# A change to a kernel

A Trainium2 kernel in Tile. Each change is traced through the code before it is run; then its result is given, and at the end why.

## The inputs

From the reference program:

~~~python
D_MODEL = 1024
BATCH = 1
SEQ = 2048
DEPTH = 1
D_INNER = D_MODEL
HEAD_DIM = 64
N_HEADS = D_INNER // HEAD_DIM
N_MIXERS = 2
GRID_W = 64
NA_ROWS = 8
NA_COLS = 16
NA_QBLOCK = 16
NA_KBLOCK = NA_QBLOCK + NA_COLS
DIL_PAIRS = ((128, 1), (512, 4), (2048, 16))
N_DIL_GROUPS = len(DIL_PAIRS)
RMS_EPS = 1e-6
NEG_INF = -1e30
kernel_name = "hybrid_natten_dilated_encoder"
_drawn_inputs = setup_inputs
def setup_inputs(seed: int = 0) -> dict:
    key = jax.random.key(seed)
    ks = jax.random.split(key, 10)
    f32 = jnp.float32
    n_in_a = 4 * D_INNER
    n_in_b = (3 * N_DIL_GROUPS + 1) * D_INNER
    return {
        "x": jax.random.normal(ks[0], (BATCH, SEQ, D_MODEL), f32),
        "norm_0": 1.0 + 0.02 * jax.random.normal(ks[1], (D_MODEL,), f32),
        "w_in_0": jax.random.normal(ks[2], (D_MODEL, n_in_a), f32) * D_MODEL ** -0.5,
        "rpb_0": 0.02 * jax.random.normal(ks[3], (N_HEADS, 2 * NA_ROWS - 1, 2 * NA_COLS - 1), f32),
        "w_out_0": jax.random.normal(ks[4], (D_INNER, D_MODEL), f32) * D_INNER ** -0.5,
        "norm_1": 1.0 + 0.02 * jax.random.normal(ks[5], (D_MODEL,), f32),
        "w_in_1": jax.random.normal(ks[6], (D_MODEL, n_in_b), f32) * D_MODEL ** -0.5,
        "w_out_1": jax.random.normal(ks[7], (D_INNER, D_MODEL), f32) * D_INNER ** -0.5,
        "norm_f": 1.0 + 0.02 * jax.random.normal(ks[8], (D_MODEL,), f32),
    }
def setup_inputs(seed=0):
    import zlib
    import numpy as np
    out = dict(_drawn_inputs(seed))
    spreads = {}
    factors = {'norm_0': 8.0, 'rpb_0': 24.106, 'norm_f': 8.985}
    for name, (base, spread) in spreads.items():
        noise = np.random.default_rng([zlib.crc32(name.encode()), seed]).standard_normal(out[name].shape)
        drawn = base * np.exp(spread * noise) if base else spread * noise
        out[name] = __import__('jax').numpy.asarray(drawn.astype(out[name].dtype))
    for name, factor in factors.items():
        out[name] = (out[name] * factor).astype(out[name].dtype)
    return out
~~~

## The kernel

This version passes the check below. Parts that the changes do not touch are left out, as marked.

~~~python
from contextlib import ExitStack
import numpy as np
import concourse.bass as bass
import concourse.tile as tile
from concourse import mybir
from concourse._compat import with_exitstack
from concourse.masks import make_identity
F32 = mybir.dt.float32
F32R = mybir.dt.float32r
BF16 = mybir.dt.bfloat16
I32 = mybir.dt.int32
AF = mybir.ActivationFunctionType
OP = mybir.AluOpType
# ... lines 14 to 16 left out
ROWS, GW, KH, KW = 32, 64, 8, 16
# ... lines 18 to 27 left out
TAB_N = [(k1 - k0) * 24 for _, k0, k1 in TABLES]
# ... lines 29 to 31 left out
def bias_tables(rpb):
    out = []
    for q0, r0, r1 in TABLES:
        for C in (0, 1):
# ... lines 36 to 40 left out
            cs = np.clip(qc - KW // 2, 0, GW - KW)
            ok = (kr >= rs) & (kr < rs + KH) & (kc >= cs) & (kc < cs + KW)
# ... lines 43 to 48 left out
def build(ctx, tc, x, xr, xt, wg, tab, w_out, n0, nf, out):
# ... lines 50 to 57 left out
    wod = {f: dram.tile([128, 4, 2, 512], F32, name=f"wod{f}") for f in ("T1", "T2", "T3", "T4")}
# ... lines 59 to 61 left out
    one = ctx.enter_context(tc.tile_pool(name="one", bufs=1))
# ... lines 63 to 65 left out
    kp = pool("kp", 2)
    qp = pool("qp", 2)
    vp = pool("vp", 2)
    vhalf = []
    def vh(shape, dt, nm):
# ... lines 71 to 73 left out
        return vhalf.pop(0)
    sp = pool("sp", 2)
# ... lines 76 to 78 left out
    emp = pool("emp", 2)
# ... lines 80 to 85 left out
    ev = pool("ev", 8)
    rbp = pool("rbp", 3)
    tiny = ctx.enter_context(tc.tile_pool(name="tiny", bufs=6))
# ... lines 89 to 91 left out
    z = ev([128, 512], BF16, "z")
    nc.vector.memset(z, 0.0)
    zp = bank(512, "zp")
    for _ in range(8):
        nc.tensor.matmul(zp, z[:, :128], z, start=True, stop=True)
    ident = one.tile([128, 128], F32, name="ident")
    make_identity(nc, ident)
    ones = one.tile([128, 128], F32, name="ones")
    nc.vector.memset(ones, 1.0)
    onesr = one.tile([128, 128], F32R, name="onesr")
    rt = one.tile([128, 16], F32, name="rt")
    rth = one.tile([128, 8], F32, name="rth")
    g0 = one.tile([128, NK], F32, name="g0")
    accs = [one.tile([128, 512], F32, name=f"acc{i}") for i in range(2)]
    nc.scalar.dma_start(g0, n0)
    def rsqrt(y, m, n):
        h = tiny.tile([128, 8], I32, name="h")[:, :n]
        a = tiny.tile([128, 8], F32, name="a")[:, :n]
        nc.vector.tensor_scalar(h, m.bitcast(I32), 1, None, op0=OP.arith_shift_right)
        nc.vector.tensor_scalar(y.bitcast(I32), h, -1, 0x5F3759DF, op0=OP.mult, op1=OP.add)
        for _ in range(3):
            nc.vector.tensor_tensor(a, y, y, OP.mult)
            nc.vector.scalar_tensor_tensor(a, a, -0.5, m, op0=OP.mult, op1=OP.mult)
            nc.vector.scalar_tensor_tensor(y, a, 1.5, y, op0=OP.add, op1=OP.mult)
    hh, hl = {}, {}
    rb = {}
    raws, wh, wl, asked_at = {}, {}, {}, {}
    woh, wol = {}, {}
    def load_item(it):
        kind, a, b = it
        t = raws[it] = raw([128, 512], F32, "raw")
        asked_at[it] = now()
        if kind == "w":
            nc.sync.dma_start(t, wg[a[0], :, 512 * b:512 * b + 512])
        else:
            nc.sync.dma_start(t, w_out[a * 128:(a + 1) * 128, b * 512:(b + 1) * 512])
    def use_item(it):
        kind, a, b = it
        state["event"] = clock[0]
        t = raws.pop(it)
        if kind == "w":
            t = t.rearrange("p (k c) -> p k c", c=256)
            if a[0] == WV[0]:
                wh[b], wl[b] = wp([128, 2, 512], F32R, "wh"), wp([128, 2, 512], F32R, "wl")
            o = (a[0] - WV[0]) * 256
            split_to(wh[b][:, :, o:o + 256], wl[b][:, :, o:o + 256], t, None)
        else:
            h, l = xs([128, 512], F32R, "woh"), xs([128, 512], F32R, "wol")
            woh[a, b], wol[a, b] = h, l
            nc.scalar.activation(h, t, AF.Copy)
            nc.vector.tensor_tensor(l, t, h.bitcast(F32), OP.subtract)
    rows = {}
    def square(t, half, tile_):
        c = t // 4
        if c not in rows:
            rows[c] = tiny.tile([128, 8], F32, name="ss")
        i = 2 * (t % 4) + half
        nc.scalar.activation(tile_, tile_, AF.Square, accum_out=rows[c][:, i:i + 1])
    def stats(c):
        ss = rows.pop(c)
        m = tiny.tile([128, 8], F32, name="m")[:, :4]
        nc.vector.tensor_tensor(m, ss[:, 0:8:2], ss[:, 1:8:2], OP.add)
        nc.vector.tensor_scalar(m, m, 1.0 / D, EPS, op0=OP.mult, op1=OP.add)
        rsqrt(rt[:, 4 * c:4 * c + 4], m, 4)
        if c < 2:
            nc.vector.tensor_scalar(rth[:, 4 * c:4 * c + 4], rt[:, 4 * c:4 * c + 4], 0.5, None, op0=OP.mult)
    dgs = {}
    def diagonal(c):
        dg = ev([128, 512], F32, "dg")
        for i in range(4):
            nc.vector.tensor_scalar(dg[:, i * 128:(i + 1) * 128], ident, rt[:, 4 * c + i:4 * c + i + 1], None,
                                    op0=OP.mult)
        dgs[c] = h, l = ev([128, 512], F32R, "dgh"), ev([128, 512], F32R, "dgl")
        nc.scalar.activation(h, dg, AF.Copy)
        nc.vector.tensor_tensor(l, dg, h.bitcast(F32), OP.subtract)
    def spread_rstd(c):
        p = bank(512, "prb")
        h, l = dgs.pop(c)
        nc.tensor.matmul(p, onesr, h, start=True, stop=False)
        nc.tensor.matmul(p, onesr, l, start=False, stop=True)
        rb[c] = rbp([128, 512], F32, "rb")
        if c < 2:
            nc.scalar.activation(lay("k", rb[c]), of("k", p), AF.Copy)
        else:
            nc.scalar.activation(rb[c], p, AF.Copy)
    def reorder_rstd(c):
        t = rbp([128, 512], F32, "rb")
        nc.scalar.activation(t.rearrange("p (s r c) -> p s r c", r=8, c=8),
                             rb[c].rearrange("p (r s c) -> p s r c", s=8, c=8), AF.Copy)
# ... lines 181 to 198 left out
    def consume(n, asked=False, turn=False):
        for _ in range(n):
# ... lines 201 to 225 left out
    def due(n):
        clock[0] += n
        while later and later[0][0] <= clock[0]:
            later.pop(0)[2]()
    written = set()
    def must(*keys):
        assert all(k in written for k in keys), keys
        for n in range(len(later) - 1, -1, -1):
            if later[n][1] in keys:
                for _ in range(n + 1):
                    later.pop(0)[2]()
                break
    def evac(kind, hp, c, p, then):
        tmp = ev([128, 512], F32, "tmp")
        nc.vector.tensor_tensor(lay(kind, tmp), of(kind, p), lay(kind, rb[c]), OP.mult)
        then.append(lambda: give(kind, hp, c, tmp))
    def give(kind, hp, c, t, bank_=False):
        while sum(e[1][0] in "kqg" for e in later) > 1:
            later.pop(0)[2]()
        s = slice(c * 512, c * 512 + 512)
        written.add((kind, hp, c))
        to, at = (lambda o: lay(kind, o), of(kind, t)) if bank_ else (lambda o: o, t)
        if kind == "g":
            sg = ev([128, 512], F32, "sg")
            nc.scalar.activation(to(sg), at, AF.Tanh, scale=0.5)
            nc.vector.scalar_tensor_tensor(to(sg), to(sg), 1.0, at, op0=OP.add, op1=OP.mult)
            store(("g", hp, c), 12, lambda: nc.sync.dma_start(sgd[hp][:, s], sg))
            return
        if bank_:
            t = ev([128, 512], F32, kind)
            nc.scalar.activation(to(t), at, AF.Copy)
        store((kind, hp, c), 12, lambda: nc.sync.dma_start((qd if kind == "q" else kd)[hp][:, s], t))
    def evac_v(u, t, p):
        v = ev([128, 512], F32, "v")
        nc.scalar.activation(v, p, AF.Copy, scale=rth[:, t:t + 1] if t < 8 else 0.5)
        dst = vd[u].rearrange("h n d -> n h d")[t * 128:t * 128 + 128]
        written.add(("v", u, t))
        store(("v", u, t), 8, lambda: nc.sync.dma_start(dst, v.rearrange("p (h d) -> p h d", h=4)))
    order7 = (1, 6, 2, 7, 5, 4, 3)
    uses = {1: ("A11", "B11"), 2: ("A12", "B21"), 3: ("S4", "B22"), 4: ("A22", "T4"),
            5: ("S1", "T1"), 6: ("S2", "T2"), 7: ("S3", "T3")}
    quarter = {"A11": 0, "A12": 1, "A21": 2, "A22": 3}
    def seven_products(us, c0, X1, also):
        seq = [(n, P) for n in range(len(us)) for P in order7]
        last = len(us) - 1
        A, F, B, U = {}, {}, {}, {}
# ... lines 272 to 277 left out
        def form(n, P):
            src = A[n, uses[P][0]]
            F[n, P] = t = wp([128, 2, 512], F32R, "f")
            split_to(t[:, 0], t[:, 1], src, HD ** -0.5 if us[n][0] == "q" else None)
        def sum_(n, f):
            a, b, o = {"S1": ("A21", "A22", OP.add), "S2": ("S1", "A11", OP.subtract),
                       "S3": ("A11", "A21", OP.subtract), "S4": ("A12", "S2", OP.subtract)}[f]
            A[n, f] = xp([128, 512], F32, "s") if f in ("S1", "S2") else A[n, {"S3": "A21", "S4": "A12"}[f]]
            nc.vector.tensor_tensor(A[n, f], A[n, a], A[n, b], o)
        def product(n, P):
            if P in (1, 6, 5):
                B[n, P] = bank(512, "pp")
                for Q in {1: (2,), 6: (7, 4), 5: (3,)}[P]:
                    B[n, Q] = B[n, P]
            x, t = X1[uses[P][1]], F.pop((n, P))
            for k in range(4):
                c = slice(k * 128, k * 128 + 128)
                for m in range(3):
                    nc.tensor.matmul(B[n, P], t[:, int(m == 2), c], x[k][int(m == 1)],
# ... lines 297 to 299 left out
        def keep(n):
            kind = us[n][0]
            U[n, 1] = ep([128, 512], F32, "p1")
            nc.scalar.activation(lay(kind, U[n, 1]), of(kind, B[n, 1]), AF.Copy)
        def add(n, i, P):
            kind = us[n][0]
            U[n, i] = xp([128, 512], F32, "u")
            nc.vector.tensor_tensor(lay(kind, U[n, i]), of(kind, B[n, P]), lay(kind, U[n, 1]), OP.add)
        def out_(n, a, c, P, u, then):
            kind, j = us[n]
            tmp = ev([128, 512], F32, "tmp")
            nc.vector.tensor_tensor(lay(kind, tmp), of(kind, B[n, P]), lay(kind, u), OP.add)
            if c0 == 0:
                nc.gpsimd.tensor_tensor(tmp, tmp, rb[c], OP.mult)
            then.append(lambda: give(kind, 2 * j + a, c, tmp))
        def ahead(i, lead=6):
            n, j = divmod(i, 7)
            if j == 5 and n + 2 <= last:
                for f in ("A21", "A22", "A11"):
                    load_w(n + 2, f)
            if j == 0 and n + 1 <= last:
                load_w(n + 1, "A12")
# ... lines 322 to 324 left out
            f = {0: "S1", 1: "S2", 2: "S3", 4: "S4"}.get(j)
            if f and n + 1 <= last:
                sum_(n + 1, f)
        def run():
            then = []
            for i, (n, P) in enumerate(seq):
# ... lines 331 to 335 left out
                elif P == 6:
                    add(n, "2", 6)
                elif P == 2:
                    if c0 == 0:
                        evac(kind, 2 * j, c0, B[n, 2], then)
                    else:
                        then.append(lambda kind=kind, j=j, p=B[n, 2]: give(kind, 2 * j, c0, p, True))
                elif P == 7:
                    add(n, "3", 7)
                elif P == 5:
                    out_(n, 1, c0 + 1, 5, U[n, "3"], then)
                elif P == 4:
                    out_(n, 1, c0, 4, U[n, 1], then)
                elif P == 3:
                    out_(n, 0, c0 + 1, 3, U[n, "2"], then)
                for f in now:
                    f()
                ahead(i)
# ... lines 354 to 356 left out
        return ahead, run
    def gain(f, k):
        r = 4 * (int(f[1]) - 1) + k
        return g0[:, r:r + 1]
    def load_x(c0, f, k, to, cols=slice(0, 512)):
        r, c = int(f[1]) - 1, int(f[2]) - 1 + c0
        nc.sync.dma_start(to[:, cols], xt[(4 * r + k) * 128:(4 * r + k + 1) * 128, c * 512 + cols.start:c * 512 + cols.stop])
    def normed(f, c, k, t):
        nc.vector.scalar_tensor_tensor(t, t, gain(f, k), rb[c], op0=OP.mult, op1=OP.mult)
    def split_to(h, l, t, scale):
        if scale is None:
            nc.scalar.activation(h, t, AF.Copy)
            nc.vector.tensor_tensor(l, t, h.bitcast(F32), OP.subtract)
        else:
            nc.scalar.activation(h, t, AF.Copy, scale=scale)
            nc.vector.scalar_tensor_tensor(l, t, scale, h.bitcast(F32), op0=OP.mult, op1=OP.subtract)
# ... lines 373 to 379 left out
    def split_v(u, a, b, ks=(0, 1), by=None, fresh=True):
        t = VR[u, a, b].rearrange("p (k c) -> p k c", c=256)
        if ks[0] == 0 and (a == 0 if by is None else a == 1) and fresh:
            W[u, b] = wp([128, 2, 512], F32R, "wh"), wp([128, 2, 512], F32R, "wl")
        s, k = slice(a * 256, a * 256 + 256), slice(ks[0], ks[-1] + 1)
        h, l = W[u, b][0][:, k, s], W[u, b][1][:, k, s]
        if by is None:
            nc.scalar.activation(h, t[:, k], AF.Copy)
        else:
            by.tensor_copy(h, t[:, k])
        nc.vector.tensor_tensor(l, t[:, k], h.bitcast(F32), OP.subtract)
        if (a, ks[-1]) == (1, 1):
# ... lines 392 to 394 left out
    def values_of(X1, u, ts, ks):
        for t in ts:
            if ks[0] == 0:
                ps[t] = bank(512, "pv")
        for k in ks:
            x = X1["B%d%d" % (k // 4 + 1, ts[0] // 4 % 2 + 1)][k % 4]
            h, l = W[u, k // 2][0][:, k % 2], W[u, k // 2][1][:, k % 2]
            for m, (a, b) in enumerate(((x[0], h), (x[0], l), (x[1], h))):
# ... lines 403 to 406 left out
    def fours(p, n, dt):
        t = p([128, n * 512], dt, "four")
        return [t[:, i * 512:i * 512 + 512] for i in range(n)]
    def places_of(slots):
        for a in slots:
            yield from fours(*a, F32R) if isinstance(a, tuple) else [a]
    RW = {}
    def weights_ahead(k, i):
        b = RW.setdefault(k, {})
        if i == 0:
            t = mkp([128, 3, 512], F32, "raww")
            b.update(zip(("B11", "B12", "B21", "B22"), [t[:, j] for j in range(3)] + [lp([128, 512], F32, "raww")]))
# ... lines 419 to 421 left out
        if 3 <= i <= 6:
            to, x_, y_, o = (("B22", "B22", "B12", OP.subtract), ("B12", "B12", "B11", OP.subtract),
                             ("B11", "B11", "B22", OP.add), ("B21", "B21", "B11", OP.subtract))[i - 3]
            nc.vector.tensor_tensor(b[to], b[x_], b[y_], o)
        if 7 <= i <= 10:
            f, t = (("T2", b["B11"]), ("T3", b["B22"]), ("T1", b["B12"]), ("T4", b["B21"]))[i - 7]
            h, l = ev([128, 512], F32R, "wh"), t.bitcast(F32R)
            split_to(h, l, t, None)
            for m, v in enumerate((h, l)):
                written.add(("wo", k, f, m))
# ... lines 432 to 435 left out
    def stage_one():
        us = [("k", j) for j in range(4)] + [(k, j) for j in range(4) for k in "qg"]
        for u, a, b in ((0, a, b) for b in range(4) for a in range(2)):
            VR[u, a, b] = xs([128, 512], F32, "raw")
        for a, b in ((a, b) for b in range(3) for a in range(2)):
            VR[1, a, b] = raw([128, 512], F32, "raw")
        VR[1, 0, 3], VR[1, 1, 3] = accs
        X1 = {f: [(xs([128, 512], F32R, "h"), xs([128, 512], F32R, "l")) for _ in range(4)]
              for f in ("B11", "B21", "B22")}
        spot = mkp([128, 3, 512], F32, "spot")
        land = {f: [p([128, 512], F32, "land") for _ in range(4)] for f, p in (("x22", xp), ("x11", vh))}
        land["x12"] = fours(kp, 2, F32)
# ... lines 448 to 459 stand in the diff
            split_to(*X1[f][k], t, scale and gain(scale, k))
        rows_in = {}
        def load_rows(*hs):
            for t, j in hs:
                rows_in[t, j] = row_at.pop(0)
                nc.sync.dma_start(rows_in[t, j], xr[t * 128:t * 128 + 128, 512 * j:512 * j + 512])
        def square_rows(*hs):
            for t, j in hs:
                row_at.append(rows_in.pop((t, j)))
                square(t, j, row_at[-1])
        def also(n, i):
            m = n + len(us) - 1
            if (m, i) == (4, 0):
                reorder_rstd(0)
                reorder_rstd(1)
            if m < 8 and i == 2:
                more_rows[m] = xp([128, 512], F32, "row"), xp([128, 512], F32, "row")
                for j in range(2):
                    nc.sync.dma_start(more_rows[m][j], xr[(8 + m) * 128:(9 + m) * 128, 512 * j:512 * j + 512])
            if m < 8 and i == 6:
                for j, t in enumerate(more_rows.pop(m)):
                    square(8 + m, j, t)
                if m in (3, 7):
                    stats(2 + m // 4)
            if (n, i) == (-3, 1):
                diagonal(2)
            if (n, i) == (-3, 3):
                spread_rstd(2)
            if (n, i) == (-3, 5):
                spot2 = mkp([128, 3, 512], F32, "spot")
                L2["x11"] = [spot2[:, k] for k in range(3)] + [lp([128, 512], F32, "land")]
                for k in range(4):
                    load_x(2, "x11", k, L2["x11"][k])
            if (n, i) == (-2, 2):
                L2["x21"] = [xp([128, 512], F32, "land") for _ in range(4)]
                for k in range(4):
                    load_x(2, "x21", k, L2["x21"][k])
# ... lines 497 to 499 left out
            if (n, i) == (-3, 4):
                diagonal(3)
            if n == 0:
                if i == 0:
                    for a, b in ((0, 0), (1, 0), (0, 1)):
                        load_v0(0, a, b)
                    X2["B11"] = [(xs([128, 512], F32R, "h"), xs([128, 512], F32R, "l")) for _ in range(4)]
                    for k in (0, 1):
                        split_to(*X2["B11"][k], L2["x11"][k], None)
                elif i == 1:
                    for a, b in ((1, 1), (0, 2), (1, 2)):
                        load_v0(0, a, b)
                    for k in (2, 3):
                        split_to(*X2["B11"][k], L2["x11"][k], None)
                    split_v(0, 0, 0)
                    split_v(0, 1, 0)
                elif i == 2:
                    X2["B21"] = [(xs([128, 512], F32R, "h"), xs([128, 512], F32R, "l")) for _ in range(4)]
                    split_v(0, 0, 1)
                elif i == 3:
                    split_v(0, 1, 1)
                    L2["x12"] = [vh([128, 512], F32, "land") for _ in range(4)]
                    for k in range(4):
                        load_x(2, "x12", k, L2["x12"][k])
                    for a in range(2):
                        load_v0(0, a, 3)
                elif i in (4, 5):
                    for k in (0, 1) if i == 4 else (2, 3):
                        split_to(*X2["B21"][k], L2["x21"][k], None)
# ... lines 529 to 531 left out
        norms = {(-2, 3): ("x11", 0), (-2, 5): ("x11", 1), (-1, 0): ("x11", 2), (-1, 1): ("x11", 3),
                 (-1, 3): ("x21", 0), (-1, 4): ("x21", 1), (-1, 5): ("x21", 2), (-1, 6): ("x21", 3)}
        ahead, run = seven_products(us, 0, X1, also)
        parts_ = slice(0, 256), slice(256, 512)
        load_v0(0, 0, 0, cols=parts_[0], by=nc.scalar)
        load_x(0, "x11", 0, land["x11"][0], parts_[0])
        nc.scalar.activation(onesr, ones, AF.Copy)
        load_v0(0, 1, 0, cols=parts_[0])
        load_x(0, "x11", 0, land["x11"][0], parts_[1])
        load_v0(0, 0, 0, cols=parts_[1])
        load_v0(0, 1, 0, cols=parts_[1])
        load("x11", 1)
        for b in (1, 2, 3):
            for j in range(2):
                for a in range(2):
                    if b == 1:
                        load_v0(0, a, b, cols=parts_[j])
                    elif j == 0:
                        load_v0(0, a, b)
                load("x%d1" % (b // 2 + 1), (2 * b + j) % 4)
        for b in range(2):
# ... lines 553 to 573 stand in the diff
            if as_[0] == 0:
                WV_[f, b] = wp([128, 2, 512], F32R, "wh"), wp([128, 2, 512], F32R, "wl")
            for a in as_:
# ... lines 577 to 583 stand in the diff
        def products_v(P, ts, ks):
            f = uses[P][0]
            for t in ts:
                if P == bank_of[P] and ks[0] == 0:
                    B[P, t] = bank(512, "pv")
                for k in ks:
                    x = X1[uses[P][1]][k]
                    h, l = (w[:, k % 2] for w in WV_[f, k // 2])
                    for m, (a, b) in enumerate(((x[0], h), (x[0], l), (x[1], h))):
                        while plan and plan[0][0] <= step[0]:
                            plan.pop(0)[1]()
                        nc.tensor.matmul(B[bank_of[P], t], a[:, t * 128:t * 128 + 128], b,
                                         start=P == bank_of[P] and k == 0 and m == 0, stop=k == 3 and m == 2,
                                         skip_group_check=True)
                        due(1)
                        step[0] += 1
        def send_v(u, t, v):
            dst = vd[u].rearrange("h n d -> n h d")[t * 128:t * 128 + 128]
            written.add(("v", u, t))
            store(("v", u, t), 8, lambda: nc.sync.dma_start(dst, v.rearrange("p (h d) -> p h d", h=4)))
        def scaled(u, t, v):
            nc.scalar.activation(v, v, AF.Copy, scale=rth[:, t:t + 1])
            send_v(u, t, v)
        def keep_v(t):
            U[1, t] = xp([128, 512], F32, "u")
            nc.scalar.activation(U[1, t], B[1, t], AF.Copy)
# ... lines 610 to 713 stand in the diff
                for h in range(2):
                    for a in ((1, 0) if h == 0 else ()):
                        t = raw_v("A11", a, 0).rearrange("p (k c) -> p k c", c=256)
                        s = slice(a * 256, a * 256 + 256)
                        hi, lo = (w[:, :1, s] for w in WV_["A11", 0])
                        if a:
                            nc.vector.tensor_copy(hi, t[:, :1])
                        else:
                            split_to(*(t_[:, parts_[h]] for t_ in X1["B11"][0]), land["x11"][0][:, parts_[h]], gain("x11", 0))
                            nc.scalar.activation(hi, t[:, :1], AF.Copy)
                        nc.vector.tensor_tensor(lo, t[:, :1], hi.bitcast(F32), OP.subtract)
                    if h:
                        split_to(*(t_[:, parts_[h]] for t_ in X1["B11"][0]), land["x11"][0][:, parts_[h]], gain("x11", 0))
                    products_v(1, (2 * h, 2 * h + 1), (0,))
                continue
            for a in range(2):
                t = raw_v("A11", a, 0).rearrange("p (k c) -> p k c", c=256)
                s = slice(a * 256, a * 256 + 256)
# ... lines 732 to 745 stand in the diff
        run()
    def stage_two():
        x12, x11, x21 = L2["x12"], L2["x11"], L2["x21"]
        x22 = [xp([128, 512], F32, "land") for _ in range(4)]
        sixth = sixths()
        for k in range(4):
            load_x(2, "x22", k, x22[k])
        slots = {"T2": places_of([(emp, 4)] + [(kp, 2)] * 2),
                 "T3": places_of([(sp, 1)] * 2 + sixth),
                 "T4": places_of([(vh, 1)] * 4 + [(emp, 4)])}
        def also(n, i):
            if then:
                then.pop(0)()
            if -10 <= n < -2:
                weights_ahead(*divmod(7 * (n + 10) + i, 14))
            if (n, i) == (-1, 5):
                again = mkp([128, 3, 512], F32, "again")
                L2["x12"] = [again[:, k] for k in range(3)] + [lp([128, 512], F32, "again")]
                for k in range(4):
                    load_x(2, "x12", k, L2["x12"][k])
            if n == 0:
                if i == 0:
# ... lines 768 to 770 left out
                    for k in range(4):
                        normed("x12", 3, k, L2["x12"][k])
                if i in (1, 2, 3):
                    consume(1)
                if i == 4:
                    consume(1)
                    X2["B12"] = [(xs([128, 512], F32R, "h"), xs([128, 512], F32R, "l")) for _ in range(4)]
                if i in (4, 5):
                    for k in (0, 1) if i == 4 else (2, 3):
                        split_to(*X2["B12"][k], L2["x12"][k], None)
                if i in (5, 6):
                    consume(2)
        ahead, run = seven_products(units_two, 2, X2, also)
# ... lines 784 to 790 left out
        def block(f, x, *ks):
            def g():
                if f not in X2:
                    X2[f] = [(xs([128, 512], F32R, "h"), xs([128, 512], F32R, "l")) for _ in range(4)]
                for k in ks:
                    normed(f, 3, k, x[k])
                    split_to(*X2[f][k], x[k], None)
# ... lines 798 to 802 left out
        def v(u, *ts):
            return lambda: [evac_v(u, t, ps[t]) for t in ts]
        def t123(*ks):
            def g():
                for k in ks:
                    a, b, c = x11[k], x12[k], x22[k]
                    e = nc.gpsimd if k == 3 else nc.vector
                    e.tensor_tensor(c, c, b, OP.subtract)
                    e.tensor_tensor(b, b, a, OP.subtract)
                    e.tensor_tensor(a, a, c, OP.add)
            return g
        def t4(*ks):
            def g():
                for k in ks:
                    nc.gpsimd.tensor_tensor(x21[k], x21[k], x11[k], OP.subtract)
            return g
        def form(f, x, *ks):
            def g():
                for k in ks:
                    h, l = next(slots[f]), next(slots[f])
                    X2.setdefault(f, []).append((h, l))
                    split_to(h, l, x[k], None)
            return g
        def t1(*ks):
            def g():
                for k in ks:
                    split_to(*X2["B12"][k], x12[k], None)
                X2["T1"] = X2["B12"]
            return g
        pair(0, (8, 9), both(w(0, 3), lambda: spread_rstd(3)), block("B12", x12, 0, 1), block("B12", x12, 2, 3),
             block("B22", x22, 0, 1))
        pair(0, (10, 11), both(v(0, 8, 9), block("B22", x22, 2, 3)), both(t123(0), t123(3)), t123(1), t123(2))
        pair(0, (12, 13), v(0, 10, 11), form("T3", x22, 0, 1), both(form("T3", x22, 2, 3), lambda: ahead(-9, -1)),
             form("T2", x11, 0, 1))
        pair(0, (14, 15), both(v(0, 12, 13), form("T2", x11, 2, 3), lambda: ahead(-8, -1)), lambda: ahead(-7, -1),
             both(lambda: ahead(-6, -1), lambda: ahead(-5), t1(0, 1)), both(lambda: ahead(-4), lambda: ahead(-3), lambda: ahead(-2)))
        ahead(-1)
        then = [both(v(0, 14, 15), t1(2, 3)), both(t4(0, 1, 2, 3), form("T4", x21, 0)), form("T4", x21, 1, 2), form("T4", x21, 3)]
        run()
        for k in range(NK):
            for c in (2, 3):
                hh[k, c], hl[k, c] = X2["B%d%d" % (k // 4 + 1, c - 1)][k % 4]
    def values_left():
        for t in range(8, 16):
# ... lines 847 to 852 left out
            for k in range(NK):
# ... lines 854 to 860 left out
                for m, (x_, w_) in enumerate(((hh[k, c], h), (hh[k, c], l), (hl[k, c], h))):
# ... lines 862 to 864 left out
            evac_v(1, t, p)
# ... lines 866 to 874 left out
    def load_k(p, T):
        r0, r1 = KEY_ROWS[T]
        must(*[("k", p, c) for c in range(r0 // 8, (r1 + 7) // 8)])
        def keys():
            KT[p, T] = t = kp([128, 1024], F32, "kt")
# ... lines 880 to 887 left out
    def load_q(p, T):
        must(("q", p, T))
        def queries():
            QT[p, T] = t = qp([128, 512], F32, "qt")
            nc.sync.dma_start(t, qd[p][:, T * 512:T * 512 + 512])
        return queries
    def load_v(p, T):
        r0, r1 = KEY_ROWS[T]
        must(*[("v", p // 4, t) for t in range(r0 // 2, (r1 + 1) // 2)])
        rows = vd[p // 4][p % 4].rearrange("(k s) d -> k s d", s=8)[8 * r0:8 * r1]
        VT[p, T] = t = vp([128, 1024], F32, "vt").rearrange("p (s d) -> p s d", s=8)
        nc.sync.dma_start(t[:8 * (r1 - r0)], rows)
    def load_sg(p, T):
        must(("g", p, T))
        SG[p, T] = sp([128, 512], F32, "sgt")
        nc.sync.dma_start(SG[p, T], sgd[p][:, T * 512:T * 512 + 512])
    def load_tab(p, T):
        def table():
# ... lines 906 to 908 left out
            t = emp([128, 1824], F32, "em")[:, :w]
# ... lines 910 to 932 left out
    def scores(i, between=None):
        p, T, cs = pairs[i]
        kt, qt = KT[p, T], QT[p, T]
        got = []
        for C in cs:
# ... lines 938 to 941 left out
            for h, b in enumerate(FOURS[C % 2]):
# ... lines 943 to 950 left out
        ST[i] = st = tiny.tile([128, 12], F32, name="st")
        for j, (C, pst) in enumerate(got):
            X[i, C], XF[i, C] = zip(*[room(T, C, s) for s in range(2)])
            for s in range(2):
                o = 2 * j + s
                ps, em = (v.rearrange("p (s k) -> p s k", s=3) for v in (pst[s], EM[p, T, HALF_TABLE[T][C // 2], C % 2, s]))
                nc.vector.tensor_tensor_reduce(X[i, C][s], ps, em, -1.0, 1e38, OP.add, OP.min, st[:, o:o + 1])
            if between and j == 0:
                between()
            for s in range(2):
                o = 2 * j + s
                nc.scalar.activation(X[i, C][s], X[i, C][s], AF.Exp, bias=st[:, o:o + 1], scale=-1.0,
                                     accum_out=st[:, 4 + o:5 + o])
    def normalise(i):
        st = ST.pop(i)
        nc.vector.reciprocal(st[:, 8:12], st[:, 4:8])
        for j, C in enumerate(pairs[i][2]):
            for s in range(2):
                o = 8 + 2 * j + s
                if i % 2 and j:
                    nc.scalar.activation(X[i, C][s], X[i, C][s], AF.Copy, scale=st[:, o:o + 1])
                else:
                    nc.gpsimd.tensor_scalar(X[i, C][s], X[i, C][s], st[:, o:o + 1], 1.0, op0=OP.mult, op1=OP.mult)
    def turns(m):
# ... lines 975 to 977 left out
        to = t.rearrange("p (s j h c q) -> p s j h c q", s=2, j=3, c=4, h=2)
        for j in range(3):
            b = [bank(512, f"ph{h}") for h in range(2)]
            at = [x.rearrange("p (s c q) -> p s c q", s=2, c=4) for x in b]
            cs = [[c for c in range(4) if 0 <= 4 * h + c - 1 + j < 8] for h in range(2)]
# ... lines 983 to 989 left out
            for h in range(2):
                c = slice(cs[h][0], cs[h][-1] + 1)
                (nc.vector.tensor_copy if h else lambda o, i_: nc.scalar.activation(o, i_, AF.Copy))(
                    to[:k, :, 2 - j, h, c], at[h][:k, :, c])
    def values(m):
# ... lines 995 to 997 left out
        vt = VT.pop((p, T))
        t = PT.pop(m).rearrange("p (s b q) -> p s b q", s=2, q=64)
        for C in range(4):
            X.pop((2 * m + C // 2, C))
            XF.pop((2 * m + C // 2, C))
# ... lines 1003 to 1009 left out
        og = ev([128, 512], F32, "og")
        nc.vector.tensor_tensor(og, o, SG.pop((p, T)), OP.mult)
        def keep():
            nc.sync.dma_start(ogd[T][:, :, slot(T, p)], og.rearrange("p (i q) -> p i q", i=4))
            written.add(("og", p, T))
            stored_at[p, T] = clock[0]
        def direct():
            t = lp([128, 512], F32R, "last")
            LAST[T] = h, l = t[:, :256], t[:, 256:]
            nc.scalar.activation(h, og[:, :256], AF.Copy)
            nc.vector.tensor_tensor(l, og[:, :256], h.bitcast(F32), OP.subtract)
# ... lines 1021 to 1024 left out
    def late_loads():
        for j in range(2):
            nc.sync.dma_start(accs[j], bass.AP(tensor=nf.tensor, offset=nf.offset + 512 * j,
                                               ap=[[0, 128], [1, 512]]))
            store(("nf", j), 40, lambda j=j: nc.scalar.activation(accs[j], accs[j], AF.Copy, scale=(0.5 * D) ** 0.5))
        late["nf"] = accs
    RES, G, Y = {}, {}, {}
    tiles = S // 256
# ... lines 1033 to 1040 left out
    def load_og(n):
        T, i = divmod(n, 4)
        must(*[("og", p, T) for p in range(NP) if slot(T, p) < parts(n)])
        if n == 1:
            G[n] = [ep([128, 4, 128], F32, "ograw") for _ in range(2)]
            for j, t in enumerate(G[n]):
# ... lines 1047 to 1052 left out
    def load_res(n, j):
        RES[n, j] = rbp([128, 512], F32, "xr")
        nc.sync.dma_start(RES[n, j], x[n * 128:n * 128 + 128, 512 * j:512 * j + 512])
    def split_og(n):
# ... lines 1057 to 1059 left out
        for j in range(2):
            s = slice(4 * j, min(4 * j + 4, parts(n)))
            r = t[j][:, :s.stop - s.start]
            nc.scalar.activation(h[:, s], r, AF.Copy)
            nc.vector.tensor_tensor(l[:, s], r, h[:, s].bitcast(F32), OP.subtract)
# ... lines 1065 to 1069 left out
    def add_rows(n, j, ps):
        xr = RES.pop((n, j))
        state["event"] = clock[0]
        if j == 0:
            Y[n] = [], tiny.tile([128, 8], F32, name="st3")
        y, st = (raw if j else ev)([128, 512], F32, "y"), Y[n][1]
        Y[n][0].append(y)
        nc.vector.tensor_tensor(y, ps, xr, OP.add)
        def square():
            nc.scalar.activation(xr, y, AF.Square, scale=0.5 ** 0.5, accum_out=st[:, j:j + 1])
            squared[0] += 1
        store(("y", n, j), 5, square)
    def finish(n):
        y, st = Y[n]
        h, r, a = st[:, 2:3], st[:, 3:4], st[:, 4:5]
        def root():
            nc.vector.tensor_scalar(a, st[:, 0:1], st[:, 1:2], 0.5 * D * EPS, op0=OP.add, op1=OP.add)
            nc.scalar.activation(h, a, AF.Ln)
            nc.scalar.activation(r, h, AF.Exp, scale=-0.5)
        def scale():
            for j in range(2):
                nc.vector.scalar_tensor_tensor(y[j], y[j], r, late["nf"][j], op0=OP.mult, op1=OP.mult)
# ... lines 1092 to 1094 left out
        if ended[0]:
            store(("y", n), 12, root)
            store(("y", n), 24, scale)
            store(("y", n), 44, send)
        else:
            roots.append((clock[0] + 8, n, root, scale, send))
    roots = []
    ended = [False]
    def run_roots():
        while roots and (roots[0][0] <= clock[0] or ended[0]):
            _, n, root, scale, send = roots.pop(0)
            root()
            store(("y", n), 6, scale)
# ... lines 1108 to 1110 left out
    for k, (n, j) in enumerate(turns_):
        place.setdefault(n, k)
    ready = dict(loaded=0, split=0, res=RES_EARLY)
# ... lines 1114 to 1119 left out
    def split_first(n):
        if ready["split"] == n < ready["loaded"] and whole(n):
            split_og(n)
            ready["split"] += 1
    split_run = [-1]
    def split_rows():
        n = ready["split"]
        if n < ready["loaded"] and "turn" in ready and place[n] <= ready["turn"] + (1 if split_run[0] == runs[0] else 3) and now() - late["loaded_at"][n] >= 40 and whole(n) \
                and sum(1 if len(g) == 2 else 2 for g in G.values()) <= 6:
            split_og(n)
            ready["split"] += 1
            split_run[0] = runs[0]
            return True
    def outputs():
# ... lines 1134 to 1137 left out
        def ahead(k, i=0):
# ... lines 1139 to 1188 left out
    A, F, B, U, R, STF = {}, {}, {}, {}, {}, {}
# ... lines 1190 to 1208 left out
    def row(n, a):
# ... lines 1210 to 1228 left out
        if P in (1, 6, 5):
# ... lines 1230 to 1251 left out
    def finish_o(n, a):
# ... lines 1253 to 1257 left out
        def scale(c):
# ... lines 1259 to 1291 left out
    def evac_o(n, P):
# ... lines 1293 to 1308 left out
        elif P == 7:
# ... lines 1310 to 1313 left out
            waits.pop(n, lambda: None)()
# ... lines 1315 to 1358 left out
        def at(t, f, *a):
            store(("tail",), t, lambda: f(*a))
# ... lines 1361 to 1380 left out
        for n, P in order_t:
# ... lines 1382 to 1502 left out
~~~

## The check

Each version is built for the chip and then run in the instruction-level simulator with its race detector on. The run must end, and the outputs must be finite and agree with the reference within bounds. A version can fail by a data race, a semaphore race, a deadlock, NaN or inf, wrong values, a read of memory that it has not written, or a refusal by the build. The simulator fills memory that was never written with NaN and refuses most reads of bytes that still belong to an earlier tile. Tile gives a tile its slot at its first write; tiles of one tag take their slots in the order in which the code first writes them, while other ready work may be reordered; a deadlock over slots is found when the kernel is built. The race detector takes semaphore waits and drains, with what follows from them, as order. Queue order serves between TensorE's matmuls and transposes, except in the row-tile case below; on another engine it does not order a compute instruction's write after an earlier compute instruction's read, whatever the distance. It also counts as data races, when nothing orders them, two engines on one PSUM bank and 32-partition quadrant, reads included; two matmuls from different row tiles of one tiling mode into one bank and quadrant; and two Pool instructions in which different Q7 cores both read or both write the same 16 partitions, the cores being counted from each operand's start partition. A wait on an engine's compute instruction covers its earlier compute instructions. Most reads of SBUF or PSUM bytes last written under another tensor's name are refused, padding included.

## Change 1, to the kernel above

~~~diff
--- before.py
+++ after.py
@@ -448,12 +448,12 @@
         land["x12"] += fours(kp, 2, F32)
         sixth = sixths()
         land["x21"] = [spot[:, k] for k in range(3)] + [lp([128, 512], F32, "land")]
-        row_at = fours(emp, 4, F32) + fours(emp, 4, F32)
-        slots = places_of([(sp, 1)] * 2 + sixth + [(emp, 4)] * 2 + [(vh, 1)] * 4 + [(kp, 2)] * 2)
+        row_at = [rbp([128, 512], F32, "row") for _ in range(3)]
+        slots = places_of([(sp, 1)] * 2 + sixth + [(emp, 4)] * 2 + [(kp, 2)] * 2 + [(vh, 1)] * 4)
         def load(f, k):
             load_x(0, f, k, land[f][k])
         def split(f, t, k, scale=None):
-            if f == "T1":
+            if f == "T4":
                 X1.setdefault(f, []).append((xs([128, 512], F32R, "h"), xs([128, 512], F32R, "l")))
             elif f[0] == "T":
                 X1.setdefault(f, []).append((next(slots), next(slots)))
@@ -553,21 +553,20 @@
             for a in range(2):
                 load_v0(1, a, b)
                 load_v0(1, a, b + 2)
-                load("x22", 2 * b + a)
+                load("x12", 2 * b + a)
         for k in range(4):
-            load("x12", k)
+            load("x22", k)
         halves_of = lambda c: [(4 * c + t, j) for t in range(4) for j in range(2)]
-        load_rows(*halves_of(0))
         U = {}
         blocks = {"A11": (0, 0), "A12": (0, 2), "A21": (1, 0), "A22": (1, 2)}
-        places_v = {"S1": "A21", "S2": "A11", "S3": "A12", "S4": "A12"}
+        places_v = {"S1": "A21", "S2": "A11", "S3": "A21", "S4": "A21"}
         WV_ = {}
         def raw_v(f, a, b):
             u, o = blocks[f]
             return VR[u, a, o + b]
         def sum_v(f, *qs):
             x, y, o = {"S1": ("A21", "A22", OP.add), "S2": ("A21", "A11", OP.subtract),
-                       "S3": ("A22", "A11", OP.subtract), "S4": ("A12", "A11", OP.subtract)}[f]
+                       "S3": ("A11", "A22", OP.subtract), "S4": ("A12", "A11", OP.subtract)}[f]
             for a, b in qs:
                 nc.vector.tensor_tensor(raw_v(places_v[f], a, b), raw_v(x, a, b), raw_v(y, a, b), o)
         def form_v(f, b, as_=(0, 1)):
@@ -577,7 +576,7 @@
                 t = raw_v(places_v.get(f, f), a, b).rearrange("p (k c) -> p k c", c=256)
                 s = slice(a * 256, a * 256 + 256)
                 split_to(WV_[f, b][0][:, :, s], WV_[f, b][1][:, :, s], t, None)
-        bank_of = {1: 1, 2: 1, 3: 3, 6: 6, 7: 6, 4: 6, 5: 5}
+        bank_of = {1: 1, 2: 1, 3: 5, 6: 6, 7: 6, 4: 6, 5: 5}
         B = {}
         plan = []
         step = [0]
@@ -610,104 +609,91 @@
         def add_v(to, P, t, x, made=None):
             U[to, t] = made or U[x, t]
             nc.vector.tensor_tensor(U[to, t], B[bank_of[P], t], U[x, t], OP.add)
-        def t3(*ks):
-            for k in ks:
-                nc.vector.scalar_tensor_tensor(land["x22"][k], land["x22"][k], gain("x22", k), T2[k], op0=OP.mult, op1=OP.subtract)
-        def t2(*ks):
-            for k in ks:
-                nc.vector.scalar_tensor_tensor(T2[k], land["x11"][k], gain("x11", k), land["x22"][k], op0=OP.mult, op1=OP.add)
-        def y12(*ks):
-            for k in ks:
-                T2[k] = ev([128, 512], F32, "y")
-                nc.scalar.activation(T2[k], land["x12"][k], AF.Copy, scale=gain("x12", k))
         def t1(*ks):
             for k in ks:
                 nc.vector.tensor_tensor(land["x12"][k], land["x12"][k], land["x11"][k], OP.subtract)
-        def t4(*ks):
+        def y1(*ks):
             for k in ks:
-                d = land["x21"][k]
-                nc.vector.scalar_tensor_tensor(d, d, gain("x21", k), T2[k], op0=OP.mult, op1=OP.subtract)
+                T2[k] = ev([128, 512], F32, "y")
+                nc.scalar.activation(T2[k], land["x12"][k], AF.Copy, scale=gain("x11", k))
+        def less(to, x, *ks):
+            for k in ks:
+                t = land[x][k]
+                nc.vector.scalar_tensor_tensor(T2[k] if to == "T2" else t, t, gain(x, k), T2[k], op0=OP.mult, op1=OP.subtract)
         T2 = {}
         spare = [ep([128, 512], F32, "u") for _ in range(2)] + [more([128, 512], F32, "u") for _ in range(2)]
+        C11 = {}
         def cut(f, x, *ks):
             for k in ks:
-                split(f, T2[k] if f == "T2" else land[x][k], k, x if f[0] == "B" else "x11" if f == "T1" else None)
+                split(f, T2[k] if f == "T2" else land[x[:3]][k], k, x if f[0] == "B" else "x11" if f == "T1" else None)
         qs = [(a, b) for b in range(2) for a in range(2)]
         def at(n, f, *a):
             plan.append((n, lambda: f(*a)))
             plan.sort(key=lambda e: e[0])
+        def copy_v(t):
+            C11[t] = ev([128, 512], F32, "v")
+            nc.scalar.activation(C11[t], B[1, t], AF.Copy)
+        def one_row(h):
+            load_rows(h)
+        at(4, form_v, "A11", 1)
+        at(8, cut, "B11", "x11", 2, 3)
         for k in range(4):
             at(14 + 6 * k, cut, "B21", "x21", k)
         for b in range(2):
             at(20 + 12 * b, form_v, "A12", b)
         for t in range(4):
             at(31 + 6 * t, keep_v, t)
+            at(79 + 6 * t, copy_v, t)
         for i, q in enumerate(qs):
-            at(50 + 6 * i, sum_v, "S1", q)
-            at(51 + 6 * i, sum_v, "S2", q)
-            at(52 + 6 * i, sum_v, "S4", q)
-            at(53 + 6 * i, cut, "B22", "x22", i)
+            at(46 + 4 * i, sum_v, "S1", q)
+            at(50 + 6 * i, t1, i)
+            at(66 + 8 * i, cut, "T1", "x12", i)
+            at(80 + 4 * i, sum_v, "S2", q)
+            at(60 + 8 * i, y1, i)
+            at(98 + 4 * i, less, "T2", "x22", i)
+            at(114 + 8 * i, cut, "T2", None, i)
+            at(150 + 4 * i, less, "T3", "x11", i)
+            at(140 + 4 * i, sum_v, "S3", q)
+            at(166 + 6 * i, cut, "T3", "x11_", i)
+            at(206 + 3 * i, sum_v, "S4", q)
+            at(184 + 4 * i, less, "T4", "x21", i)
+            at(204 + 6 * i, cut, "T4", "x21_", i)
+            at(258 + 5 * i, cut, "B22", "x22", i)
         for b in range(2):
-            at(64 + 10 * b, form_v, "S4", b)
-        at(76, square_rows, *halves_of(0)[:4])
-        for k in range(4):
-            at(80 + 4 * k, y12, k)
-            at(82 + 4 * k, t3, k)
-            at(84 + 4 * k, t2, k)
-            at(100 + 4 * k, cut, "T2", None, k)
-        at(96, square_rows, *halves_of(0)[4:])
-        at(97, load_rows, *halves_of(1))
-        at(98, stats, 0)
-        for b in range(2):
-            at(112 + 10 * b, form_v, "S2", b)
+            at(62 + 10 * b, form_v, "S1", b)
+            at(112 + 8 * b, form_v, "S2", b)
+            at(156 + 10 * b, form_v, "S3", b)
+            at(216 + 9 * b, form_v, "A22", b)
+            at(256 + 9 * b, form_v, "S4", b)
         for t in range(4):
-            at(120 + 3 * t, lambda t=t: evac_v(0, t, B[1, t]))
-        for t in range(4):
-            at(120 + 6 * t + 7, lambda t=t: add_v(3, 3, t, 1, spare[t]))
-        for i, q in enumerate(qs):
-            at(146 + 4 * i, sum_v, "S3", q)
-        for k in range(4):
-            at(150 + 4 * k, cut, "T3", "x22", k)
-        for b in range(2):
-            at(160 + 10 * b, form_v, "S3", b)
-        for t in range(4):
-            at(144 + 12 * t + 13, add_v, 3, 6, t, 3)
-        at(136, square_rows, *halves_of(1)[:4])
-        at(144, square_rows, *halves_of(1)[4:])
-        for k in range(4):
-            at(180 + 2 * k, t1, k)
-            at(190 + 3 * k, cut, "T1", "x12", k)
-            at(194 + 3 * k, t4, k)
-            at(206 + 4 * k, cut, "T4", "x21", k)
-        at(210, stats, 1)
-        for b in range(2):
-            at(216 + 8 * b, form_v, "A22", b)
-        for t in range(4):
-            at(192 + 12 * t + 13, lambda t=t: add_v("3", 7, t, 1, ev([128, 512], F32, "u3")))
-        for b in range(2):
-            at(256 + 8 * b, form_v, "S1", b)
-        for t in range(4):
-            at(240 + 12 * t + 13, add_v, 1, 4, t, 1)
-            at(240 + 12 * t + 17, lambda t=t: scaled(1, t, U[1, t]))
-        at(270, ahead, -9, -1)
-        at(276, ahead, -8, -1)
-        at(282, diagonal, 0)
-        at(288, ahead, -7, -1)
-        at(292, ahead, -6, -1)
-        at(296, lambda: spread_rstd(0))
-        at(297, diagonal, 1)
-        at(301, ahead, -5)
-        at(308, ahead, -4)
-        at(312, lambda: spread_rstd(1))
-        at(316, ahead, -3)
-        at(322, ahead, -2)
-        at(330, ahead, -1)
-        def last_v(t):
-            add_v(3, 5, t, 3)
-            add_v("3", 5, t, "3")
-        for t in range(4):
-            at(288 + 12 * t + 13, last_v, t)
-            at(288 + 12 * t + 18, lambda t=t: [scaled(0, 4 + t, U[3, t]), scaled(1, 4 + t, U["3", t])])
+            at(163 + 6 * t + 24, lambda t=t: add_v(2, 6, t, 1, spare[t]))
+            at(211 + 6 * t + 24, lambda t=t: add_v(3, 7, t, 1, ev([128, 512], F32, "u3")))
+            at(213 + 6 * t + 24, lambda t=t: add_v(3, 5, t, 3))
+            at(259 + 6 * t + 24, lambda t=t: add_v(1, 4, t, 1))
+            at(307 + 6 * t + 24, lambda t=t: add_v(2, 3, t, 2))
+            at(232 + 3 * t, lambda t=t: scaled(0, t, C11[t]))
+            at(288 + 12 * t, lambda t=t: scaled(1, t, U[1, t]))
+            at(280 + 4 * t, lambda t=t: scaled(1, 4 + t, U[3, t]))
+            at(311 + 6 * t + 24, lambda t=t: scaled(0, 4 + t, U[2, t]))
+        hs = halves_of(0) + halves_of(1)
+        for i, h in enumerate(hs):
+            at(100 + 8 * i, load_rows, h)
+            at(122 + 8 * i, square_rows, h)
+        at(224, stats, 0)
+        at(272, stats, 1)
+        at(276, ahead, -9, -1)
+        at(280, ahead, -8, -1)
+        at(284, diagonal, 0)
+        at(290, ahead, -7, -1)
+        at(294, ahead, -6, -1)
+        at(298, diagonal, 1)
+        at(302, ahead, -5)
+        at(306, lambda: spread_rstd(0))
+        at(310, ahead, -4)
+        at(317, lambda: spread_rstd(1))
+        at(318, ahead, -3)
+        at(324, ahead, -2)
+        at(331, ahead, -1)
         for k in range(2):
             if k == 0:
                 WV_["A11", 0] = wp([128, 2, 512], F32R, "wh"), wp([128, 2, 512], F32R, "wl")
@@ -732,14 +718,13 @@
                 split_to(*(w[:, 1:, s] for w in WV_["A11", 0]), t[:, 1:], None)
             cut("B11", "x11", 1)
             products_v(1, range(4), (1,))
-        form_v("A11", 1)
-        cut("B11", "x11", 2, 3)
         products_v(1, range(4), (2, 3))
-        for P in (2, 3):
-            products_v(P, range(4), (0, 1))
+        products_v(2, range(4), (0, 1))
+        products_v(2, range(4), (2, 3))
+        for P in (5, 6, 7, 4, 3):
+            products_v(P, range(4), (0,))
+            products_v(P, range(4), (1,))
             products_v(P, range(4), (2, 3))
-        for P in (6, 7, 4, 5):
-            products_v(P, range(4), range(4))
         while plan:
             plan.pop(0)[1]()
         VR.clear()
~~~

### Trace

1. The diff, hunk by hunk.
 - Hunk 1: `row_at` becomes three `rbp` tiles. `slots` puts `(kp, 2)` before `(vh, 1)`. `split` takes `xs` tiles for T4 instead of T1.
 - Hunk 2: x12 is loaded before x22 and the early `load_rows` goes. `places_v` puts S3 and S4 in A21, and S3 becomes A11 − A22.
 - Hunk 3: `bank_of[3]` becomes 5.
 - Hunk 4: new helpers `y1`, `less`, `copy_v`, `one_row`; most of the `plan` is rewritten.
 - Hunk 5: `form_v("A11", 1)` and the `cut` of B11 move into the plan. The order becomes P1, P2, 5, 6, 7, 4, 3, the last five split over k as (0), (1), (2, 3).

2. Algebra of the weights.
 - S1 overwrites A21 with A21 + A22, and S2 overwrites A11 with S1 − A11.
 - S3 = place A11 − A22 = S2 − A22 = A21 − A11, which is the negative of the usual S3.
 - S4 = A12 − S2.
 - S3 (140..152) overwrites S1 after `form_v("S1")` at 62 and 72. S4 (206..215) overwrites S3 after its forms at 156 and 166. A11 is formed before S2 at 80. The weights hold.

3. Algebra of the inputs.
 - `t1` gives raw x12 − x11. `gain` uses only `f[1]`, so x11's gain is right for x12 as well.
 - T2 = B22 − T1.
 - `less("T3","x11")` gives B11 − T2 = B12 − B22, negated like S3, so P7 keeps its sign.
 - `less("T4","x21")` gives B21 − T2, negated, and `add_v(1, 4, t, 1)` adds it, so C21 is right.
 - B22 is cut at 258 from x22, which `less` leaves intact because it writes `T2[k]`. The identities close.

4. Row buffers: can three `rbp` tiles run out? Loads come at 100+8i and squares at 122+8i. The load for i=3 is at 124, after square 0 at 122, so `row_at` has an entry; in the last trip load 15 is at 220 and square 12 at 218. `stats(0)` at 224 follows square 7 at 178, and `stats(1)` at 272 follows square 15 at 242. `rb` is first written at 306. This closes.

5. Slots of `ev` (8). The y tiles at 60, 68, 76, 84 and the v tiles at 79, 85, 91, 97 make eight. The y tiles are last read by `less("T4")` at 184..196, before u3 at 235. The v tiles are scaled at 232..241 and sent 8 steps later. `diagonal(0)` at 284 needs three and finds those four released. This closes.

6. How the generator `slots` is shared out. The sequence is sp 2, `sixth`, emp 8, kp 4, vh 4. Stage two forms T3 from `[(sp, 1)] * 2 + sixth`, eight places for four (h, l) pairs, so `sixth` supplies six, and the total is 24. T4 now uses `xs`, so the users in plan order are T1 (66..90), T2 (114..138) and T3 (166..184), eight places each.
 - T1 takes the two sp and the six of `sixth`.
 - T2 takes the two emp tiles.
 - T3 takes kp, kp for k=0; kp, kp for k=1; vh, vh for k=2; vh, vh for k=3.

7. Who holds kp and vh when T3 is cut? `land["x12"]` fills both kp tiles. Its last reads are `y1` at 84 and the T1 cut at 90, so T3 k=0 at 166 and k=1 at 172 get their slots.
 For vh, `land = {... (("x22", xp), ("x11", vh))}` puts all four x11 tiles there. `vp = pool("vp", 2)` holds [128, 1024] tiles, as `load_v` shows, and `vhalf.pop(0)` hands out halves: x11[0] and x11[1] in one slot, x11[2] and x11[3] in the other. The body of `vh` is left out.
 The old T4 took vh at 206 from x21, after x11's last read in `t1` at 186. Now T3's own source is x11: `less("T3","x11",i)` writes `land["x11"][i]` in place, and `cut("T3","x11_",i)` reads `land[x[:3]][k]`, the same tile.

8. Does T3 ever need the slot of the tile it is reading? By hand:
 - k=2 at 178: h and l are two halves of a new vp tile. The slot of x11[0], x11[1] is free, since their last reads were the cuts at 166 and 172. The source x11[2] lies in the other slot.
 - k=3 at 184: h and l are halves of a second new vp tile. The first slot holds T3 k=2, which P7's matmuls read at 216 and later. The other slot holds x11[2], x11[3].
 The first write is `nc.scalar.activation(h, t, AF.Copy)` with t = x11[3]. The tile gets its slot at that write, and the slot is released only after every access to x11[3], among them this read and the subtraction `tensor_tensor(l, t[...], ...)`. The write waits for a release that waits for the write.

9. Could another slot open? The T3 k=2 tile is released after P7's last k=2 matmul. `products_v(7, range(4), (2, 3))` issues t=0 k=2, then t=0 k=3, which reads the missing tile, then t=1 k=2. TensorE completes matmuls in program order, as the Trainium skill says of that engine, so the t=1 matmuls stay behind the blocked one. No slot opens.
 Does the unseen body of `vh` matter? If each half had a slot of its own, k=2 would take those of x11[0] and x11[1], k=3's h that of x11[2], and k=3's l would need that of x11[3], which the subtraction writing l reads. The cycle stays.

10. PSUM reads, briefly. P6 occupies steps 144..191 and P7 starts at 192 in the same bank 6. `add_v(2, 6, t, 1, ...)` comes at 187+6t: 187, 193, 199, 205. P7's k=0 matmuls for t=2 are steps 198..200 and for t=3 201..203. At t=2 the read comes after one P7 matmul has added into B[6, 2], and at t=3 after three. U2 then carries part of P7, and C12 is finite but wrong. P7's reads at 235+6t against P4 from 240 show the same for t=2 (247 after 246) and t=3 (253 after 251). Tile orders these accesses, so no race follows.

11. Weighing. Two faults stand. The values fault of step 10 needs a running kernel. The slot cycle of step 8 holds under every schedule and is found while the kernel is built, so it should be met first. The forecast is a deadlock over the vp slots at the T3 cut for k=3.

Verdict before the run: it deadlocks (chance of passing: 3 in 100).

### Result

The version deadlocked.

~~~text
DeadlockException: Deadlock detected!
Tile four_645 (needed by I-646, InstActivation from kernel.py::368) is waiting for a slot of tag 'vp' of pool 'vp' (bufs=2); all of that tag's slots are held by four_633, land_219.
If the tiles on a line above must be live at the same time, raise bufs= for their tag or give some of them another tag.
  line 1483, in kernel: with tile.TileContext(nc) as tc:
~~~

## Trying a fix

Step 8 found this. `four_645`, whose waiting writer I-646 is `split_to`'s Copy at line 368, is T3's k=3 place; `four_633` is its k=2 place, and `land_219` holds `x11[2]` and `x11[3]`. These fill `vp` (bufs=2). Step 10's late bank-6 reads also need moving.

~~~diff
--- before.py
+++ after.py
@@ -454,5 +454,5 @@
             load_x(0, f, k, land[f][k])
         def split(f, t, k, scale=None):
-            if f == "T4":
+            if f == "T3":
                 X1.setdefault(f, []).append((xs([128, 512], F32R, "h"), xs([128, 512], F32R, "l")))
             elif f[0] == "T":
@@ -667,6 +667,6 @@
             at(256 + 9 * b, form_v, "S4", b)
         for t in range(4):
-            at(163 + 6 * t + 24, lambda t=t: add_v(2, 6, t, 1, spare[t]))
-            at(211 + 6 * t + 24, lambda t=t: add_v(3, 7, t, 1, ev([128, 512], F32, "u3")))
+            at(151 + 6 * t + 24, lambda t=t: add_v(2, 6, t, 1, spare[t]))
+            at(199 + 6 * t + 24, lambda t=t: add_v(3, 7, t, 1, ev([128, 512], F32, "u3")))
             at(213 + 6 * t + 24, lambda t=t: add_v(3, 5, t, 3))
             at(259 + 6 * t + 24, lambda t=t: add_v(1, 4, t, 1))
~~~

T3 goes to `xs`, where 24 + 8 = 32 tiles stay live; stage two keeps 32 too. T4 takes `kp` and `vh` from 204, after the last read of x11 at 184. Reads at 175+6t and 223+6t follow each sum (174+6t, 222+6t) and precede the next product (192+3t, 240+3t). `u3` at 223 follows the y tiles' end at 196. Left-out pool sizes and stage one's tail remain the risk, smaller than the support from these counts. Chance of passing: 80 in 100.

The patched version gave wrong values.

~~~text
output 0 (1, 2048, 1024): relative error 9.412e-01 (under 2e-2 is asked for); farthest at (0, 694, 978): 22.54077911376953 for -31.79274559020996
~~~

### A second try, on top of the first

The deadlock is gone, and the run now ends with a fault that it hid: relative error 9.412e-01. `X1` serves two users. `less("T3", "x11", i)` leaves B11 − T2 = B12 − B22, so P7's input is negated. `sum_v` negates its S3 to match, which keeps the value products right. `stage_one` then hands the same `X1` to `seven_products(us, 0, X1, also)`, whose `sum_` still forms S3 = A11 − A21. Its P7 has the wrong sign, and `add(n, "3", 7)` carries that into both outputs with a = 1, for k, q and g. Stage two's `t123` forms B22 − B12 and needs the old sign. So `sum_` must reverse S3 for `c0 == 0` only, which keeps the changed input and value sums.

~~~diff
--- before.py
+++ after.py
@@ -282,5 +282,6 @@
         def sum_(n, f):
             a, b, o = {"S1": ("A21", "A22", OP.add), "S2": ("S1", "A11", OP.subtract),
-                       "S3": ("A11", "A21", OP.subtract), "S4": ("A12", "S2", OP.subtract)}[f]
+                       "S3": ("A21", "A11", OP.subtract) if c0 == 0 else ("A11", "A21", OP.subtract),
+                       "S4": ("A12", "S2", OP.subtract)}[f]
             A[n, f] = xp([128, 512], F32, "s") if f in ("S1", "S2") else A[n, {"S3": "A21", "S4": "A12"}[f]]
             nc.vector.tensor_tensor(A[n, f], A[n, a], A[n, b], o)
~~~

With `c0 == 0` both factors of P7 are negated and the product is the usual one; with `c0 == 2` nothing changes. S3 still lands in A21, and S4 reads only A12 and S2. The instruction count, slots and timing stay as they were. The other stage-one sums (T1, T2 and the already added T4) recount correctly against `sum_`. What remains is a second values fault in the left-out lines. Chance of passing: 93 in 100.

The patched version passed the check.

The run confirms the edits of both tries together; the patched version was not run on a chip. They cure the deadlock and P7's sign. No run tested the moved bank-6 reads alone. T4 gives up its `xs` places.

The second cause's "`add(n, "3", 7)` carries that into both outputs with a = 1" is false: it serves the `c0 + 1` output. The `c0` output gets P7 from the bank that P6, P7 and P4 share.

## Why change 1 failed

A first write cannot wait for a slot whose release depends on that same instruction. The rule comes from Tile's slot release. Before the change, T4 took the `vh` places at 206, after `t1` last read x11 at 186.

When one factor of a product changes sign, the other factor, or the sum that takes the product, must change with it, for every user of the operand. The old `t3` and both S3 sums kept the usual sign. A partial sum in a shared bank must be read before the next product adds to it.

On a chip. The build stops while the instructions are being ordered, so no program exists and nothing reaches a chip.

The trace in hindsight. Step 8 decided the deadlock: T3 k=3 must take a `vp` slot held either by the tile it reads or by T3 k=2.

Step 9 used TensorE's own order, which does not by itself fix the order that the build chooses; the message, which still lists `four_633`, agrees with its conclusion. Steps 7 and 8 rested on the left-out body of `vh`; the message, naming one `land` tile and one `four` tile as all the holders, settles that halves share a slot.

Step 3's identities hold for the value products, but it did not follow `X1` into `seven_products`, where S3 kept its old sign. Step 11 therefore counted two faults where there were three.

Step 10's fault recounts correctly: reads at 199 and 205 follow P7's matmuls from 198 and 201, and those at 247 and 253 follow P4's from 246 and 249. Both sets of reads were moved in the first try, so no run shows this fault alone.

To carry over. When a change reassigns a list of reused slots to other consumers, check for each consumer whether its source tile lives in the same pool and whether a slot is free without releasing the tile that the first write reads. When it flips the sign of a shared operand, check every user of that operand.
